# A change to a kernel

A Trainium2 kernel in raw Bass. Each change is traced through the code before it is run; then its result is given, and at the end why.

## The inputs

From the reference program:

~~~python
D_MODEL = 1024
BATCH = 1
SEQ = 1024
DEPTH = 2
N_MIXERS = 2
EXPAND = 2
D_INNER = EXPAND * D_MODEL
POOL_WINDOWS = (2, 4, 8, 16)
N_POOL_GROUPS = len(POOL_WINDOWS)
POOL_GROUP_DIM = D_INNER // N_POOL_GROUPS
SB_HEADS = 16
SB_QK_DIM = 64
SB_V_DIM = D_INNER // SB_HEADS
SB_QK_WIDTH = SB_HEADS * SB_QK_DIM
Q_BLOCK = 128
RMS_EPS = 1e-6
N_POOL_LAYERS = (DEPTH + 1) // 2
N_SB_LAYERS = DEPTH // 2
DEPTH_2 = 1
CHUNK = 64
N_MIXERS_2 = 3
N_LAYERS_A = len(range(0, DEPTH_2, N_MIXERS_2))
N_LAYERS_B = len(range(1, DEPTH_2, N_MIXERS_2))
N_LAYERS_C = len(range(2, DEPTH_2, N_MIXERS_2))
D_FF = 4 * D_MODEL
CONV_W = 4
GDN_DK = 128
GDN_DV = 128
GDN_HEADS = D_MODEL // GDN_DK
GDN_QK = GDN_HEADS * GDN_DK
GDN_V = GDN_HEADS * GDN_DV
GDN_CONV_CH = 2 * GDN_QK + GDN_V
GDN_IN = GDN_CONV_CH + GDN_V + 2 * GDN_HEADS
S5_GROUP = 16
S5_GROUPS = D_MODEL // S5_GROUP
S5_STATE = 64
M2_INNER = 2 * D_MODEL
M2_HEAD_DIM = 64
M2_HEADS = M2_INNER // M2_HEAD_DIM
M2_GROUPS = 8
def setup_inputs(seed=0):
    out = dict(first_inputs(seed))
    for name, value in second_inputs(seed + 1).items():
        if name != "x":
            out[name + "_2"] = value
    return out
def setup_inputs(seed=0):
    import zlib
    import numpy as np
    out = dict(_drawn_inputs(seed))
    spreads = {}
    factors = {'pool_scale': 4.441,
     'norm_mix_g_2': 3.075,
     'norm_mlp_g_2': 11.326,
     'gdn_o_norm_g_2': 17.82,
     'final_norm_g_2': 7.672}
    for name, (base, spread) in spreads.items():
        noise = np.random.default_rng([zlib.crc32(name.encode()), seed]).standard_normal(out[name].shape)
        drawn = base * np.exp(spread * noise) if base else spread * noise
        out[name] = __import__('jax').numpy.asarray(drawn.astype(out[name].dtype))
    for name, factor in factors.items():
        out[name] = (out[name] * factor).astype(out[name].dtype)
    return out
~~~

## The kernel

This version passes the check below. Parts that the changes do not touch are left out, as marked.

~~~python
import concourse.bass as bass
from concourse import mybir
from concourse.alu_op_type import AluOpType as ALU
from contextlib import ExitStack, contextmanager
import numpy as np
F32, F32R = mybir.dt.float32, mybir.dt.float32r
ACT = mybir.ActivationFunctionType
P = 128
S, D, DI = 1024, 1024, 2048
HALF = 512
KC, TT = D // P, S // P
GROUPS, WINDOWS = 4, (2, 4, 8, 16)
PAD = max(WINDOWS)
# ... lines 14 to 17 left out
    def add(self, k=1):
        self.n += k
        return self.value()
    def value(self, ahead=0):
        v = self.base + self.n + ahead
        assert v > 0 or self.turn is None
        return v if self.turn is None else self.turn * self.per + v
# ... lines 25 to 42 left out
def build(nc, t, out):
    ctx = ExitStack()
    with ctx:
        at = [16640]
        def place(name, shape, dt=F32, offset=None):
            size = int(np.prod(shape[1:])) * 4
            if offset is None:
                offset = at[0]
                at[0] += (size + 31) // 32 * 32
            assert offset + size <= 229344, (name, offset + size)
            return nc.alloc_sbuf_tensor_at(name, shape, dt, offset=offset)
        def sem(name):
            return ctx.enter_context(nc.semaphore(name))
        raw = [place(f"weights_raw_{s}", [P, KC * P]) for s in range(2)]
# ... lines 57 to 63 stand in the diff
        A_hi = place("state_a_hi", [P, KC, S], F32R)
        A_lo = place("state_a_lo", [P, KC, S], F32R)
        free0 = at[0]
# ... lines 67 to 98 left out
        hacc_o = place("stream_again", [P, KC, S])
# ... lines 100 to 102 left out
        out_nat = nc.alloc_sbuf_tensor_at("out_natural", [P, TT, D], F32, offset=free0 + KC * S * 4)
        KB = 1024
        a0, b0, tail0 = A_hi.manual_sbuf_range[0], free0 + KC * S * 4, free0 + 3 * KC * S * 4
        BLOCKS = ("b11", "b21", "b22", "t3", "t1", "t2", "t4")
        PRODUCTS = ("b11", "t2", "t3", "t1", "b21", "t4", "b22")
# ... lines 108 to 115 left out
        first_stage = nc.alloc_sbuf_tensor_at("relu_blocks_staged", [P, 3, 2, HALF], F32R, offset=a0 + 16 * KB)
        second_stage = nc.alloc_sbuf_tensor_at("relu_sums_staged", [P, 4, 2, HALF], F32R, offset=a0 + 32 * KB)
        first_stage_f, second_stage_f = (x[:, :, :, :].bitcast(F32) for x in (first_stage, second_stage))
        r_first = nc.alloc_sbuf_tensor_at("relu_first", [P, S], F32, offset=a0 + 28 * KB)
        down_hi = [nc.alloc_sbuf_tensor_at(f"down_weights_hi_{s}", [P, HALF], F32R, offset=a0 + (48 + 2 * s) * KB) for s in range(3)]
        down_lo_w = [nc.alloc_sbuf_tensor_at(f"down_weights_lo_{s}", [P, HALF], F32R, offset=a0 + (54 + 2 * s) * KB) for s in range(3)]
        WH = [x[:, :] for x in down_hi] + [x[:, c:c + HALF] for x in w_hi for c in (0, HALF)]
        WL = [x[:, :] for x in down_lo_w] + [x[:, c:c + HALF] for x in w_lo for c in (0, HALF)]
        row_sum = [nc.alloc_sbuf_tensor_at(f"down_weights_row_sum_{s}", [P, HALF], F32, offset=a0 + (60 + 2 * s) * KB) for s in range(2)]
# ... lines 125 to 133 stand in the diff
        x_sum = nc.alloc_sbuf_tensor_at("x_square_sum", [P, TT], F32, offset=pool_lo.manual_sbuf_range[0] + 3 * D * 4)
        pool_sum, pool_square = pool_hi.manual_sbuf_range[0] + 2 * S * 4, pool_lo.manual_sbuf_range[0] + 2 * S * 4
        pool_sum = nc.alloc_sbuf_tensor_at("pool_square_sum", [P, S], F32, offset=pool_sum)
        pool_square = [nc.alloc_sbuf_tensor_at(f"pool_square_{s}", [P, S], F32, offset=pool_square + s * S * 4) for s in range(2)]
# ... lines 138 to 145 left out
        vn, kd, Dm, QD, NT, X, XT, oT = (place(n, [P, TT, P]) for n in
# ... lines 147 to 172 left out
        psum = ctx.enter_context(nc.psum_tensor("banks", [P, 8, HALF], F32))
# ... lines 174 to 194 left out
        PRE = {n: i + 1 for i, n in enumerate(["ones", "zeros", "eps", "ab0", "ab1", "ax", "cl", "sp", "decay", "g", "G", "Gn", "bn", "gl", "dl", "neg"])}
        PRA = {n: i + 1 for i, n in enumerate(["alog", "exp", "ln", "beta", "kdec", "cd", "eg"])}
# ... lines 197 to 201 left out
        pool_chunk, pool_squared, pool_summed, pool_mean = sem("pool_chunk_final"), sem("pool_squared"), sem("pool_summed"), sem("pool_mean")
        mix_chunk, mix_squared, mix_summed, mix_mean = sem("mix_chunk_final"), sem("mix_squared"), sem("mix_summed"), sem("mix_mean")
# ... lines 204 to 211 stand in the diff
        p_pe, p_dve, p_act, p_pool = sem("prep_products"), sem("prep_vector"), sem("prep_scalar"), sem("prep_masked")
        row_landed, silu_in, silu_done, conv_step = sem("row_landed"), sem("silu_in"), sem("silu_done"), sem("conv_step")
# ... lines 214 to 220 left out
        down_done, down_copied, down_taken, down_added = sem("down_products"), sem("first_product_copied"), sem("down_products_taken"), sem("shared_sum_added")
# ... lines 222 to 232 left out
        class Events:
# ... lines 234 to 245 left out
            def did(self, name, ins):
                kind = 0 if (self.mine, 0) in EVENTS and name in EVENTS[self.mine, 0][1] else 1
                s, names = EVENTS[self.mine, kind]
                assert names[self.next[kind] % len(names)] == name, (name, names[self.next[kind] % len(names)])
                self.next[kind] += 1
                ins.then_inc(s, 1)
        HOPS = 34
        MEAN_BANK = 1
        DOWN = [(j, x) for x in PRODUCTS for j in (0, 1)] + [(j, x) for j in (2, 3) for x in PRODUCTS]
        DOWN_AT = {y: q for q, y in enumerate(DOWN)}
        TAKEN_AT = {y: n for n, y in enumerate(y for y in DOWN if y[1] != "b11")}
        SUMS_AT = {y: n for n, y in enumerate((j, s) for j, x in DOWN for s in {"b11": ("s1", "s3", "s2"), "b21": ("s4",)}.get(x, ()))}
# ... lines 258 to 265 stand in the diff
            lower, upper = slice(0, HALF), slice(HALF, 2 * HALF)
            return {"b11": first[:, lower], "t2": first[:, lower], "t3": second[:, lower], "t1": row_sum[j % 2][:, :],
                    "b21": first[:, upper], "t4": second[:, upper], "b22": first[:, upper]}[x]
# ... lines 269 to 278 left out
        EARLY = {10: (0,), 11: (1,)}
        def step_of(n):
# ... lines 281 to 287 stand in the diff
        w_in0, w_out0 = rows(t["pool_w_in"]), rows(t["pool_w_out"])
        w_grp = t["pool_w"].rearrange("a g (k p) n -> p (a g k) n", p=P)
# ... lines 290 to 295 left out
        def _(sp):
            def load_x(j):
                sp.dma_start(x_in[:, 2 * j:2 * j + 2, :], x_nat[:, 2 * j:2 * j + 2, :]).then_inc(x_landed[j], 16)
            def vec(dst, src, landed=consts_landed):
                sp.dma_start(dst, src, allow_slow_non_contiguous=True).then_inc(landed, 16)
# ... lines 301 to 311 left out
            def vec2(dst, src):
                sp.dma_start(dst, src, allow_slow_non_contiguous=True).then_inc(c_consts, 16)
# ... lines 314 to 334 left out
            vec(gains[:, 0, :], t["norm_g"][0].rearrange("(k p) -> p k", p=P), gain_landed)
# ... lines 336 to 339 left out
            load_x(3)
            vec(gains[:, 1, :], t["norm_g"][1].rearrange("(k p) -> p k", p=P))
# ... lines 342 to 348 stand in the diff
                load_pair(g + 1, 0)
            load_group(GROUPS - 1, True)
# ... lines 351 to 512 left out
            def store_blocks(n):
                for w, (ready, part, staged) in enumerate(((2, slice(0, 3), first_stage_f), (4, slice(3, 7), second_stage_f))):
                    sp.wait_ge(relu_lo, 4 * n + ready)
                    sp.dma_start(r_dram[part, :, n, :, :].rearrange("i p w n -> p i w n"), staged).then_inc(relu_stored[w], 16)
# ... lines 517 to 520 left out
            def load_block(g, x):
                for w, part in enumerate(block_parts(x)):
                    sp.dma_start(part.bitcast(F32), r_dram[BLOCKS.index(x), :, 4 * g:4 * g + 4, w, :]).then_inc(block_landed[x], 16)
# ... lines 524 to 546 left out
            load_block(0, "b21")
            store_blocks(15)
            for w, x in enumerate(("t4", "b22")):
                sp.wait_ge(relu_stored[w], 16 * 16)
                load_block(0, x)
            for g in range(4):
                for j, last in ((2, 0), (3, 1)):
                    sp.wait_ge(down_split_lo, N_DOWN * g + DOWN_AT[last, "b22"] + 1)
                    load_down(g, j)
                if g < 3:
                    for j, last in ((0, 2), (1, 3)):
                        sp.wait_ge(down_split_lo, N_DOWN * g + DOWN_AT[last, "b22"] + 1)
                        load_down(g + 1, j)
# ... lines 560 to 567 stand in the diff
        N_CONSTS = 11 + GROUPS * (PAD + 1)
        @block.gpsimd
        def _(pool):
            pool.memset(ident[:, :], 0.0).then_inc(consts_made, 1)
            pool.memset(mean_of[:, :], 1.0 / D).then_inc(consts_made, 1)
            pool.memset(eps_col[:, 0:1], EPS).then_inc(consts_made, 1)
            pool.memset(eps_col[:, 1:2], EPS * EPS).then_inc(consts_made, 1)
            pool.memset(eps_col[:, 2:3], 0.0).then_inc(consts_made, 1)
            pool.wait_ge(consts_made, 5)
            pool.affine_select(out=ident[:, :], in_=ident[:, :], compare_op=ALU.not_equal, fill=1.0, base=0,
# ... lines 578 to 602 left out
            def sum_squares(chunk, squared, summed, total, square):
                pool.wait_ge(chunk, 1)
                pool.memset(total[:, :], 0.0).then_inc(summed, 1)
                for c in range(KC - 1):
                    pool.wait_ge(squared, c + 1)
                    pool.wait_ge(summed, c + 1)
                    pool.tensor_tensor(total[:, :], total[:, :], square[c % len(square)][:, :], ALU.add).then_inc(summed, 1)
            for c in range(TT):
                pool.wait_ge(x_squared, c + 1)
                pool.tensor_tensor(x_diag[:, c, :], ident[:, :], x_sum[:, c:c + 1].to_broadcast([P, P]), ALU.mult).then_inc(x_diagonal, 1)
# ... lines 613 to 624 left out
            def weigh(n):
# ... lines 626 to 628 left out
                ins = pool.tensor_tensor(b, b, left[c][:, HALF - w + 1:HALF + 1], ALU.mult)
                if k == 1:
# ... lines 631 to 633 left out
                    ins = pool.tensor_copy(left[c][:, HALF:HALF + 1], left[c][:, HALF - w:HALF - w + 1])
                if k == 2:
# ... lines 636 to 638 left out
                    ins = pool.memset(left[c][:, HALF:HALF + 1], 1.0)
# ... lines 640 to 698 left out
            def invert_blocks():
# ... lines 700 to 702 left out
                for j in range(1, BLK - 1):
# ... lines 704 to 707 left out
                    pool.tensor_tensor(t, Xb[:, j + 1:, j:j + 1].to_broadcast([TT * P // BLK, below, j]),
                                       Xb[:, j:j + 1, 0:j].to_broadcast([TT * P // BLK, below, j]), ALU.mult).then_inc(block_step, 1)
# ... lines 710 to 735 left out
                ev.head = e
                head()
# ... lines 738 to 744 stand in the diff
            st_lo, sq, nd = Tally(), Tally(), Tally()
            ph, yh = Tally(), Tally()
            def gemm(kc, cols, rhs, ready=None):
# ... lines 748 to 750 left out
                for m in range(cols):
                    for h in range(2):
                        bank = half.fixed % 4
# ... lines 754 to 776 left out
            def first_part(slot, h, k):
                bank, at = 2 * slot + h, k * P
# ... lines 779 to 813 left out
            def pool_out_by_halves(rhs):
# ... lines 815 to 817 left out
                for r in range(2):
                    for m in range(2):
                        for h in range(2):
                            bank = (base + 2 * m + h) % 4
# ... lines 822 to 848 left out
            def gemm_part(part_tile, h, k0, k1, rhs, end=KC):
                slot, bank = part_tile % 2, half.fixed % 2
# ... lines 851 to 1049 left out
            def out2_tile(between):
# ... lines 1051 to 1053 left out
                for first, end in ((0, OUT_K), (OUT_K, KC)):
                    for h in range(2):
                        bank = (half.fixed + h) % 4
# ... lines 1057 to 1194 left out
            for h in range(2):
                for w in range(2):
                    slot, bank = (tile.fixed + w) % 2, half.fixed % 4
# ... lines 1198 to 1200 left out
                    for k in range(KC):
                        hi, lo = Bs(k, slice(h * HALF, h * HALF + HALF))
                        whi, wlo = w_hi[slot][:, k * P:k * P + P], w_lo[slot][:, k * P:k * P + P]
                        pe.matmul(psum[:, bank, :], whi, hi, start=(k == 0), stop=False)
                        pe.matmul(psum[:, bank, :], whi, lo, start=False, stop=False)
# ... lines 1206 to 1251 stand in the diff
                copied.add(4)
            down("first")
# ... lines 1254 to 1266 stand in the diff
            sdone, nd, npe = Tally(), Tally(), Tally()
            gi, pi, yi = Tally(), Tally(), Tally()
            def split_weights(done):
# ... lines 1270 to 1274 left out
                act.activation(w_hi[slot][:, :], raw[slot][:, :], ACT.Copy).then_inc(weights_hi, 1)
            def root(dst, mean, which):
                act.activation(dst, mean, ACT.Ln, bias=eps_col[:, which:which + 1]).then_inc(norm_act, 1)
                act.wait_ge(norm_act, nd.add())
                act.activation(dst, dst, ACT.Exp, scale=-0.5).then_inc(norm_act, 1)
# ... lines 1280 to 1284 left out
            for n in range(2 * KC):
                k, hs = n % KC, slice(n // KC * HALF, n // KC * HALF + HALF)
                act.wait_ge(x_copied, n + 1)
                act.activation(A_hi[:, k, hs], hacc[:, k, hs], ACT.Copy, scale=gains[:, 0, k:k + 1]).then_inc(state_hi, 1)
                if n % 2:
# ... lines 1290 to 1293 left out
                    act.activation(x_square[c % 2][:, :], x_in[:, c, :], ACT.Square, accum_out=x_sum[:, c:c + 1]).then_inc(x_squared, 1)
# ... lines 1295 to 1297 left out
            act.wait_ge(consts_landed, 16 * N_CONST_DMA)
            def group(last, first=False):
                for step in range(14):
# ... lines 1301 to 1308 left out
                    if step < 8 and step % 2 == 0:
                        act.wait_ge(pooled_in, pi.add())
                        act.activation(pool_hi[:, step // 2, :], win[0][:, PAD:], ACT.Copy).then_inc(pooled_hi_done, 1)
# ... lines 1312 to 1314 left out
                    elif step == 8 or step == 9:
                        for c in range(2):
# ... lines 1317 to 1319 left out
                            act.activation((yA_hi, pool_hi)[step - 8][:, c, :], gated[:, 2 * (step - 8) + c, :], ACT.Copy).then_inc(y_hi_done, 1)
                    if last and step == 9:
                        act.preload_act_table_set(LN_EXP)
                    for c in range(2 * (step - 10), 2 * (step - 10) + 2) if last and step >= 10 else ():
                        act.wait_ge(pool_chunk, c + 1)
                        act.activation(A_hi[:, c, :], hacc[:, c, :], ACT.Copy, scale=gains[:, 1, c:c + 1]).then_inc(state_hi, 1)
# ... lines 1326 to 1415 left out
            for c in range(KC):
# ... lines 1417 to 1420 left out
                for w in range(2):
                    if c >= 2:
                        act.wait_ge(mid_summed, 2 * c - 3 + w)
                    act.activation((squares_o if c else y_stage)[w][:, :], hacc_o[:, c, :], ACT.Square,
                                   scale=gains[:, 2, c:c + 1] if w else 1.0).then_inc(mid_squared, 1)
# ... lines 1426 to 1465 left out
            def norm_roots(which):
                squares = (qn, k_next)["qk".index(which)]
                for h in range(2):
                    ev.wait("pe", f"{which}_sum{h}")
                    ev.did(f"{which}_ln{h}", act.activation(squares[:, 4 * h:4 * h + 4, :].rearrange("p c n -> p (c n)"), psum[:, 7, :], ACT.Ln,
                                                            bias=eps_col[:, 0:1], scale=float(D)))
# ... lines 1472 to 1543 left out
            act.activation(kdec_s[:, :, :], kdec_s[:, :, :], ACT.Exp).then_inc(pre_act, 1)
            act.activation(cd_s[:, :, :], glast[:, :, :], ACT.Exp).then_inc(pre_act, 1)
            act.activation(eg_s[:, :, :], Gn[:, :, :], ACT.Exp).then_inc(pre_act, 1)
# ... lines 1547 to 1567 left out
            def next_state(i):
                c = CHUNK_ORDER[i]
                act.wait_ge(mix_chunk, i + 1)
                act.activation(B_hi[:, c, :], hacc_o[:, c, :], ACT.Copy, scale=gains[:, 4, c:c + 1]).then_inc(state_hi, 1)
                act.wait_ge(mix_summed, i + 1)
                act.activation(mix_square[:, :], hacc_o[:, c, :], ACT.Square).then_inc(mix_squared, 1)
            split_weights(halves.value())
            halves.add(8)
            for i in range(KC):
                next_state(i)
                if i in (2, 4, 5):
                    split_weights(halves.value())
# ... lines 1580 to 1587 stand in the diff
                    act.wait_ge(bank_full, halves.value(0 if b >= 5 else -1))
                if x == "b11":
                    act.wait_ge(down_landed[j % 2], came[j % 2].value(64 * over + 32 * (j // 2 + 1)))
                elif x == "t2":
                    act.wait_ge(down_sums, sums.value(N_SUMS * over + SUMS_AT[j, "s2"] + 1))
                elif x == "b22":
                    act.wait_ge(down_sums, sums.value(N_SUMS * over + SUMS_AT[j, "s4"] + 1))
                act.activation(WH[b % 7], down_source(j, x), ACT.Copy).then_inc(down_split_hi, 1)
# ... lines 1596 to 1598 left out
            root(inv[:, :], two_banks(4), 0)
            def up_pair(last=False):
# ... lines 1601 to 1604 left out
                if last:
                    halves.add(2)
                    for b in range(6):
                        down_weights_hi(b, True)
                act.wait_ge(relu_in, ri.add(2))
                act.activation(first_stage[:, 0, 0, :], r_first[:, 0:HALF], ACT.Copy).then_inc(relu_hi, 1)
                act.activation(first_stage[:, 1:3, 0, :], first_stage_f[:, 1:3, 1, :], ACT.Copy).then_inc(relu_hi, 1)
                for part in (0, 2):
                    act.wait_ge(relu_sums, rs.add(2))
                    act.activation(second_stage[:, part:part + 2, 0, :], second_stage_f[:, part:part + 2, 1, :], ACT.Copy).then_inc(relu_hi, 1)
            for n in range(4):
                up_pair()
            with turns(act, 2, [(tile, 8), (landed[0], 64), (landed[1], 64), (halves, 16), (ri, 8), (rs, 16)]):
                for n in range(4):
# ... lines 1619 to 1656 stand in the diff
            tile, half = Tally(), Tally()
            sth, npe, nact = Tally(), Tally(), Tally()
            gs, phd, yhd = Tally(), Tally(), Tally()
            def chain(ins):
                ins.then_inc(dve_step, 1)
# ... lines 1662 to 1666 left out
            def take():
                bank = half.fixed % 4
# ... lines 1669 to 1697 left out
            dve.wait_ge(consts_landed, 16 * N_CONST_DMA)
# ... lines 1699 to 1704 left out
            def group(g, last, first=False):
                for s in range(14):
                    if s >= 8 or s % 2 == 0:
                        split_weights()
                    if s < 8 and s % 2 == 0:
                        for h in range(2):
# ... lines 1711 to 1713 left out
                            ins = dve.tensor_tensor(xb[:, PAD + h * HALF:PAD + h * HALF + HALF], src, inv[:, h * HALF:h * HALF + HALF], ALU.mult)
# ... lines 1715 to 1717 left out
                        for d in range(4):
                            dst = win[d % 2]
# ... lines 1720 to 1727 left out
                        ins = dve.scalar_tensor_tensor(out=win[0][:, PAD:], in0=win[1][:, PAD:], scalar=win_inv[:, bass.ds(g, 1)],
# ... lines 1729 to 1734 left out
                    elif s < 8:
                        for h in range(2):
                            src = take()
                            ins = dve.tensor_tensor(gated[:, s // 2, h * HALF:h * HALF + HALF], src, inv[:, h * HALF:h * HALF + HALF], ALU.mult)
# ... lines 1739 to 1741 left out
                    elif s < 10:
                        if s == 8:
                            dve.wait_ge(gate_silu, gs.add(4))
                        for m in range(2):
                            c = 2 * (s - 8) + m
                            for h in range(2):
                                src = take()
                                dst = gated[:, c, h * HALF:h * HALF + HALF]
                                ins = dve.scalar_tensor_tensor(out=dst, in0=src, scalar=pscale[:, bass.ds(g * 4 + c, 1)], in1=dst, op0=ALU.mult, op1=ALU.mult)
# ... lines 1751 to 1753 left out
                    else:
                        for c in (2 * (s - 10), 2 * (s - 10) + 1):
                            for h in range(2):
                                src = take()
                                dst = hacc[:, c, h * HALF:h * HALF + HALF]
# ... lines 1759 to 1793 left out
            def take2():
                bank = half.fixed % 2
# ... lines 1796 to 1893 left out
            with turns(dve, 4, [(tile, 2), (half, 4), (ysh, 2), (back[0], 16), (back[1], 16)]) as i:
                for m in range(2):
# ... lines 1896 to 1900 left out
                    for h in range(2):
                        src = take()
                        dst = hacc_o[:, bass.ds(2 * i + m, 1), h * HALF:h * HALF + HALF].rearrange("p a n -> p (a n)")
                        dve.tensor_tensor(dst, dst, src, ALU.add).then_inc(bank_free, 1)
            for c in range(KC):
                split_weights()
                for h in range(2):
                    src = take()
                    dst = hacc_o[:, c, h * HALF:h * HALF + HALF]
# ... lines 1910 to 1952 left out
            did("sp", dve.tensor_tensor(sp8[:, :], sp8[:, :], gT8[:, :], ALU.max))
# ... lines 1954 to 1962 left out
            def tap(dst, i, which, done=conv_done):
# ... lines 1964 to 1967 left out
                else:
                    dve.wait_ge(conv_step, cst.value())
                    ins = dve.scalar_tensor_tensor(out=dst[:, :], in0=xc[:, i:i + S], scalar=w, in1=dst[:, :], op0=ALU.mult, op1=ALU.add)
# ... lines 1971 to 2030 left out
            def add_to(hacc, m, h, src):
                dst = hacc[:, m, h * HALF:h * HALF + HALF]
# ... lines 2033 to 2179 left out
            for i in range(5, KC):
# ... lines 2181 to 2183 left out
                dve.wait_ge(stream_back[c % 2], back[c % 2].add(16))
                take_chunk(i)
# ... lines 2186 to 2193 stand in the diff
                first, second = down_raw[j % 2]
                if x == "b11":
                    dve.tensor_tensor(row_sum[j % 2][:, :], second[:, 0:HALF], second[:, HALF:2 * HALF], ALU.add).then_inc(down_sums, 1)
                    dve.wait_ge(down_sums, sums.value(N_SUMS * over + SUMS_AT[j, "s1"] + 1))
                    dve.tensor_tensor(second[:, 0:HALF], first[:, 0:HALF], second[:, 0:HALF], ALU.subtract).then_inc(down_sums, 1)
                    dve.wait_ge(down_split_lo, rounded.value(b + 1))
                    dve.wait_ge(down_sums, sums.value(N_SUMS * over + SUMS_AT[j, "s3"] + 1))
                    dve.tensor_tensor(first[:, 0:HALF], row_sum[j % 2][:, :], first[:, 0:HALF], ALU.subtract).then_inc(down_sums, 1)
                elif x == "b21":
                    dve.wait_ge(down_split_lo, rounded.value(b + 1))
                    dve.tensor_tensor(first[:, HALF:2 * HALF], first[:, HALF:2 * HALF], first[:, 0:HALF], ALU.subtract).then_inc(down_sums, 1)
            split_weights()
            dve.wait_ge(norm_act, nact.add(2))
            def evict(w, h):
                src = take()
                hs = slice(h * HALF, h * HALF + HALF)
                dve.tensor_tensor(first_stage_f[:, 1 + h, 1, :] if w else r_first[:, hs], src, inv[:, hs], ALU.mult).then_inc(bank_free, 1)
# ... lines 2211 to 2214 left out
            def up_pair(first=False, last=False):
# ... lines 2216 to 2242 left out
                t3, t1, t2, t4 = (second_stage_f[:, s, 1, :] for s in range(4))
                if not first:
                    dve.wait_ge(relu_stored[1], rst.value())
                dve.tensor_tensor(t1, r12, r11, ALU.subtract).then_inc(relu_sums, 1)
                dve.tensor_tensor(t3, r22, r12, ALU.subtract).then_inc(relu_sums, 1)
                dve.wait_ge(relu_sums, rs.value(1))
                dve.tensor_tensor(t2, r22, t1, ALU.subtract).then_inc(relu_sums, 1)
                dve.wait_ge(relu_sums, rs.value(3))
                dve.tensor_tensor(t4, r21, t2, ALU.subtract).then_inc(relu_sums, 1)
                dve.wait_ge(relu_sums, rs.add(4))
                if last:
                    down_weights_lo(5)
# ... lines 2255 to 2258 left out
                for stage, stage_f, part in ((first_stage, first_stage_f, 1), (second_stage, second_stage_f, 0), (second_stage, second_stage_f, 2)):
                    dve.wait_ge(relu_hi, rh.add())
                    dve.tensor_tensor(stage[:, part:part + 2, 1, :], stage_f[:, part:part + 2, 1, :], stage_f[:, part:part + 2, 0, :], ALU.subtract).then_inc(relu_lo, 1)
# ... lines 2262 to 2264 left out
            with turns(dve, 2, [(tile, 8), (half, 16), (rin, 8), (rh, 16), (rs, 16), (rst, 64)]):
                for n in range(4):
# ... lines 2267 to 2284 stand in the diff
                    dve.tensor_tensor(u, v, bank, ALU.add).then_inc(down_taken, 1)
                    dve.wait_ge(down_taken, mine)
                    for c in (c12, c21):
                        dve.tensor_tensor(c, c, u, ALU.add).then_inc(down_added, 1)
                elif x == "t3":
                    dve.tensor_tensor(v, u, bank, ALU.add).then_inc(down_taken, 1)
# ... lines 2291 to 2326 stand in the diff
        'gdn_w_out_2', 'final_norm_g_2']
_OUTS = [((1, 1024, 1024), 'float32')]
# ... lines 2329 to 2344 left out
~~~

## The check

Each version is built for the chip and then run in the instruction-level simulator with its race detector on. The run must end, and the outputs must be finite and agree with the reference within bounds. A version can fail by a data race, a semaphore race, a deadlock, NaN or inf, wrong values, a read of memory that it has not written, or a refusal by the build. The simulator fills memory that was never written with NaN and refuses most reads of bytes that still belong to an earlier tile.

## Change 1, to the kernel above

~~~diff
--- before.py
+++ after.py
@@ -57,7 +57,7 @@
         w_hi = [place(f"weights_hi_{s}", [P, KC * P], F32R) for s in range(2)]
         w_lo = [place(f"weights_lo_{s}", [P, KC * P], F32R) for s in range(2)]
         inv = place("inv_rms", [P, S])
-        gains = place("norm_gains", [P, 6, KC])
+        gains = place("norm_gains", [P, 5, KC])
         ident = place("identity", [P, P])
         mean_of = place("mean_matrix", [P, P])
         eps_col = place("eps_column", [P, 3])
@@ -125,9 +125,11 @@
         down_raw = [[nc.alloc_sbuf_tensor_at(f"down_weights_raw_{s}", [P, KC * P], F32, offset=tail0 + 4 * s * KB) for s in range(2)], raw]
         first_product = [nc.alloc_sbuf_tensor_at(f"first_product_{s}", [P, HALF], F32, offset=tail0 + (8 + 4 * s) * KB) for s in range(2)]
         shared_sum = [nc.alloc_sbuf_tensor_at(f"shared_sum_{s}", [P, HALF], F32, offset=tail0 + (10 + 4 * s) * KB) for s in range(2)]
-        last_square = nc.alloc_sbuf_tensor_at("last_square", [P, S], F32, offset=tail0 + 12 * KB)
-        last_sum = nc.alloc_sbuf_tensor_at("last_square_sum", [P, S], F32, offset=inv.manual_sbuf_range[0])
-        inv_col = nc.alloc_sbuf_tensor_at("inv_rms_by_token", [P, TT], F32, offset=tail0 + 16 * KB)
+        last_square = nc.alloc_sbuf_tensor_at("last_square", [P, 4, P], F32, offset=tail0 + 12 * KB)
+        last_gain = nc.alloc_sbuf_tensor_at("last_gain_row", [P, KC, P], F32, offset=inv.manual_sbuf_range[0])
+        row_squares = nc.alloc_sbuf_tensor_at("row_squares_by_chunk", [P, TT, KC], F32, offset=tail0 + 16 * KB)
+        row_square = nc.alloc_sbuf_tensor_at("row_squares", [P, TT], F32, offset=tail0 + 16 * KB + 256)
+        inv_col = nc.alloc_sbuf_tensor_at("inv_rms_by_token", [P, TT], F32, offset=tail0 + 16 * KB + 288)
         mix_sum, mix_square = squares_o
         x_square = [nc.alloc_sbuf_tensor_at(f"x_square_{s}", [P, D], F32, offset=pool_lo.manual_sbuf_range[0] + s * D * 4) for s in range(2)]
         x_diag = nc.alloc_sbuf_tensor_at("x_square_sum_diagonal", [P, TT, P], F32, offset=pool_lo.manual_sbuf_range[0] + 2 * D * 4)
@@ -204,8 +206,8 @@
         mid_chunk, mid_squared, mid_summed, mid_mean, mid_means_joined = (sem(n) for n in
             ("mid_chunk_final", "mid_squared", "mid_summed", "mid_mean", "mid_means_joined"))
         conv_in_zeroed = sem("conv_in_zeroed")
-        last_chunk, last_squared, last_summed, last_mean = sem("last_chunk_final"), sem("last_squared"), sem("last_summed"), sem("last_mean")
-        last_scaled, last_turned, last_copied, last_root = sem("last_gained"), sem("last_turned"), sem("last_copied"), sem("last_root")
+        last_squared, last_summed, last_gain_landed = sem("last_squared"), sem("last_squares_summed"), sem("last_gain_landed")
+        last_turned, last_copied, last_root = sem("last_turned"), sem("last_copied"), sem("last_root")
         out_by_dve, out_by_act = sem("out_scaled_by_vector"), sem("out_scaled_by_scalar")
         blocks_saved, blocks_back, inverse_saved, x_blocks = sem("blocks_saved"), sem("blocks_back"), sem("inverse_saved"), sem("x_blocks")
         block_step, row_asked = sem("block_step"), sem("row_asked")
@@ -258,8 +260,18 @@
         DOWN_BANK = {"b11": 0, "b21": 0, "t2": 1, "t3": 2, "t4": 2, "t1": 3, "b22": 3}
         PAIR_IN_BANKS = {0: 3, 1: 1, 2: 0, 3: 2}
         LEAD, N_DOWN, N_TAKEN, N_SUMS = 6, len(DOWN), len(TAKEN_AT), len(SUMS_AT)
-        LAST_ORDER = (0, 4, 1, 5, 2, 6, 7, 3)
-        def down_bank(j, x):
+        DOWN_LAST = DOWN[:14] + [(j, x) for j in (2, 3) for x in ("b11", "t2", "t3", "b21", "t4")] + [(j, x) for x in ("t1", "b22") for j in (2, 3)]
+        LAST_AT = {y: n for n, y in enumerate(y for y in DOWN_LAST if y[1] != "b11")}
+        TURNS = {14: [(0, 0)], 15: [(4, 0)], 16: [(1, 0)], 17: [(5, 0)], 18: [(0, 1)], 19: [(2, 0)], 20: [(6, 0)], 21: [(4, 1)],
+                 22: [(1, 1), (5, 1)], 23: [(3, 0)], 24: [(7, 0)], 25: [(6, 1)], 26: [(7, 1)], 27: [(2, 1)], 28: [(3, 1)]}
+        TURN_AT = {y: n for n, y in enumerate(y for q in sorted(TURNS) for y in TURNS[q])}
+        def last_product(c, h):
+            return c % 4, (("b21", "b22"), ("t4", "t1"))[c // 4][h]
+        def down_list(kind):
+            return (DOWN_LAST, LAST_AT) if kind == "last" else (DOWN, TAKEN_AT)
+        def down_bank(j, x, kind="mid"):
+            if kind == "last" and j == 3 and x in ("t1", "b22"):
+                return DOWN_BANK["b11"]
             return 4 * (j == 1) + DOWN_BANK[x]
         def down_source(j, x):
             first, second = down_raw[j % 2]
@@ -281,7 +293,7 @@
             k, c = n % NS // 4, n % 4
             return k, c, HALF if k == 2 else c * P + P, (0, 1, 1)[k], (0, 1, 0)[k]
         H2 = SB_HEADS // 2 - 1
-        N_CONST_DMA = 6
+        N_CONST_DMA = 5
         x_nat = t["x"].rearrange("b (t p) d -> p (b t) d", p=P)
         def rows(w):
             return w.rearrange("a (k p) n -> p (a k) n", p=P)
@@ -342,7 +354,6 @@
             vec(gains[:, 2, :], t["norm_f"].rearrange("(k p) -> p k", p=P))
             vec(gains[:, 3, :], t["norm_mix_g_2"][0].rearrange("(k p) -> p k", p=P))
             vec(gains[:, 4, :], t["norm_mlp_g_2"][0].rearrange("(k p) -> p k", p=P))
-            vec(gains[:, 5, :], t["final_norm_g_2"].rearrange("(k p) -> p k", p=P))
             vec(pscale[:, :], t["pool_scale"][0].rearrange("(k p) -> p k", p=P))
             with turns(sp, GROUPS - 1, [(tile, 14)]) as g:
                 load_group(g)
@@ -560,8 +571,10 @@
                     for x in PRODUCTS:
                         sp.wait_ge(down_done, N_DOWN * g + DOWN_AT[3, x] + 1)
                         load_block(g + 1, x)
-            for by, n, c in ((out_by_dve, 1, 0), (out_by_act, 1, 5), (out_by_dve, 2, 1), (out_by_dve, 3, 2), (out_by_act, 2, 6),
-                             (out_by_dve, 4, 3), (out_by_act, 3, 7), (out_by_dve, 5, 4)):
+                if g == 0:
+                    sp.dma_start(last_gain[:, :, :].rearrange("p k n -> p (k n)"), t["final_norm_g_2"].partition_broadcast(P)).then_inc(last_gain_landed, 16)
+            for by, n, c in ((out_by_dve, 1, 0), (out_by_dve, 2, 1), (out_by_dve, 3, 2), (out_by_dve, 4, 3),
+                             (out_by_dve, 5, 4), (out_by_act, 1, 7), (out_by_dve, 6, 5), (out_by_dve, 7, 6)):
                 sp.wait_ge(by, n)
                 sp.dma_start(out_rows[:, c, :], out_nat[:, c, :]).then_inc(out_stored, 16)
             sp.wait_ge(out_stored, 16 * TT)
@@ -738,7 +751,6 @@
             ev.head = HEADS - 2
             head()
             sum_squares(mix_chunk, mix_squared, mix_summed, mix_sum, [mix_square])
-            sum_squares(last_chunk, last_squared, last_summed, last_sum, [last_square])
         @block.tensor
         def _(pe):
             tile, half = Tally(), Tally()
@@ -1206,46 +1218,59 @@
                         last = pe.matmul(psum[:, bank, :], wlo, hi, start=False, stop=(k == KC - 1))
                     last.then_inc(bank_full, 1)
             tile.add(2)
-            def turn_chunk(i):
-                c = LAST_ORDER[i]
-                pe.wait_ge(last_scaled, i + 1)
-                if i >= 2:
-                    pe.wait_ge(last_copied, i - 1)
-                for t in range(TT):
-                    last = pe.transpose(psum[:, 4 + 2 * (i % 2) + t // 4, (t % 4) * P:(t % 4) * P + P], hacc_o[:, c, t * P:t * P + P], ident[:, :])
+            def turn_half(c, h):
+                e = TURN_AT[c, h]
+                pe.wait_ge(down_taken, taken.value(LAST_AT[last_product(c, h)] + 1))
+                if e == 0:
+                    pe.wait_ge(down_taken, taken.value(LAST_AT[1, "b22"] + 1))
+                if e >= 4:
+                    pe.wait_ge(last_copied, e - 3)
+                for t in range(4):
+                    last = pe.transpose(psum[:, 4 + e % 4, t * P:t * P + P], hacc_o[:, c, (4 * h + t) * P:(4 * h + t + 1) * P], ident[:, :])
                 last.then_inc(last_turned, 1)
             split, landed, taken, copied = Tally(), Tally(), Tally(), Tally()
             def down(kind):
-                turn_at = {16: 0, 17: 1, 20: 2, 21: 3, 24: 4, 25: 5} if kind == "last" else {}
-                for q, (j, x) in enumerate(DOWN):
+                products, taken_at = down_list(kind)
+                for q, (j, x) in enumerate(products):
                     before = PAIR_IN_BANKS[j]
                     def wait_taken(pair, product):
-                        pe.wait_ge(down_taken, taken.value(TAKEN_AT[pair, product] + 1 - N_TAKEN * (pair == before and j < 2)))
+                        if pair == before and j < 2:
+                            pe.wait_ge(down_taken, taken.value(TAKEN_AT[pair, product] + 1 - N_TAKEN))
+                        else:
+                            pe.wait_ge(down_taken, taken.value(taken_at[pair, product] + 1))
                     pe.wait_ge(down_split_lo, split.value(q + 1))
                     if j == 0:
                         pe.wait_ge(block_landed[x], landed.value(32))
                     if kind == "first" and j == 0 and x in ("b11", "t2", "t3", "t1"):
                         pe.wait_ge(bank_free, half.value(1 + (DOWN_BANK[x] - half.fixed) % 4))
                     elif x in ("b11", "t3", "t1"):
-                        if kind != "first" or j != 1:
+                        if kind == "last" and (j, x) == (3, "t1"):
+                            wait_taken(3, "b21")
+                        elif kind == "last" and (j, x) == (2, "t1"):
+                            wait_taken(0, "b22")
+                        elif kind != "first" or j != 1:
                             wait_taken(before, {"b11": "b21", "t3": "t4", "t1": "b22"}[x])
                     elif x == "b21":
                         pe.wait_ge(down_copied, copied.value(j + 1))
                     elif x in ("t4", "b22"):
-                        pe.wait_ge(down_taken, taken.value(TAKEN_AT[j, {"t4": "t3", "b22": "t1"}[x]] + 1))
-                    bank, onto = down_bank(j, x), x in ("b21", "t4", "b22")
+                        pe.wait_ge(down_taken, taken.value(taken_at[j, {"t4": "t3", "b22": "t1"}[x]] + 1))
+                    bank, onto = down_bank(j, x, kind), x in ("b21", "t4", "b22")
                     blk_hi, blk_lo = block_parts(x)
                     for k in range(4):
+                        if kind == "last" and q == N_DOWN - 1 and k == 2:
+                            for y in TURNS[q]:
+                                turn_half(*y)
                         whi, wlo = WH[q % 7][:, k * P:k * P + P], WL[q % 7][:, k * P:k * P + P]
                         hi, lo = blk_hi[:, k, :], blk_lo[:, k, :]
                         pe.matmul(psum[:, bank, :], whi, hi, start=(k == 0 and not onto), stop=False, skip_group_check=True)
                         pe.matmul(psum[:, bank, :], whi, lo, start=False, stop=False, skip_group_check=True)
                         last = pe.matmul(psum[:, bank, :], wlo, hi, start=False, stop=(k == 3), skip_group_check=True)
                     last.then_inc(down_done, 1)
-                    if q in turn_at:
-                        if turn_at[q] == 1:
-                            pe.wait_ge(down_taken, taken.value(TAKEN_AT[1, "b22"] + 1))
-                        turn_chunk(turn_at[q])
+                    for y in TURNS.get(q, ()) if kind == "last" and q < N_DOWN - 1 else ():
+                        turn_half(*y)
+                if kind == "last":
+                    for y in TURNS[N_DOWN]:
+                        turn_half(*y)
                 split.add(N_DOWN)
                 landed.add(32)
                 taken.add(N_TAKEN)
@@ -1254,13 +1279,6 @@
             with turns(pe, 2, [(split, N_DOWN), (landed, 32), (taken, N_TAKEN), (copied, 4)]):
                 down("mid")
             down("last")
-            turn_chunk(6)
-            for part, x in enumerate((last_sum, last_square)):
-                pe.wait_ge(*((last_squared, KC) if part else (last_summed, KC)))
-                for c in range(TT):
-                    last = pe.matmul(psum[:, MEAN_BANK, c:c + 1], x[:, c * P:c * P + P], mean_of[:, 0:1], start=(part == c == 0), stop=(part == 1), skip_group_check=True)
-            last.then_inc(last_mean, 1)
-            turn_chunk(7)
         @block.scalar
         def _(act):
             tile, landed, halves = Tally(), [Tally(), Tally()], Tally()
@@ -1580,8 +1598,8 @@
                     halves.add(2)
             ri, rs = Tally(), Tally()
             prod, sums, came = Tally(), Tally(), [Tally(), Tally()]
-            def down_weights_hi(b, first=False):
-                over, (j, x) = b // N_DOWN, DOWN[b % N_DOWN]
+            def down_weights_hi(b, first=False, products=DOWN):
+                over, (j, x) = b // N_DOWN, products[b % N_DOWN]
                 if not first or b >= 7:
                     act.wait_ge(down_done, prod.value(b - 6))
                 elif b >= 3:
@@ -1619,38 +1637,50 @@
                     up_pair()
             for n in range(4):
                 up_pair(last=(n == 3))
-            def last_chunk_scaled(i):
-                c = LAST_ORDER[i]
-                act.wait_ge(last_chunk, i + 1)
-                act.wait_ge(last_summed, i + 1)
-                act.activation(last_square[:, :], hacc_o[:, c, :], ACT.Square).then_inc(last_squared, 1)
-                act.activation(hacc_o[:, c, :], hacc_o[:, c, :], ACT.Copy, scale=gains[:, 5, c:c + 1]).then_inc(last_scaled, 1)
+            def square_half(c, h):
+                e = TURN_AT[c, h]
+                act.wait_ge(last_turned, e + 1)
+                if e:
+                    act.wait_ge(last_squared, e)
+                bank = psum[:, 4 + e % 4, :]
+                if (c, h) == (3, 1):
+                    act.activation(last_square[:, :, :].rearrange("p t n -> p (t n)"), bank, ACT.Square).then_inc(last_squared, 1)
+                    return
+                for t in range(4):
+                    ins = act.activation(last_square[:, t, :], bank[:, t * P:t * P + P], ACT.Square, accum_out=row_squares[:, 4 * h + t, c:c + 1])
+                ins.then_inc(last_squared, 1)
+            def last_norm(h):
+                ts = slice(4 * h, 4 * h + 4)
+                act.wait_ge(last_summed, 1 + 2 * h)
+                act.activation(inv_col[:, ts], row_square[:, ts], ACT.Ln, bias=eps_col[:, 0:1], scale=1.0 / D).then_inc(last_root, 1)
+                act.wait_ge(last_root, 2 * h + 1)
+                act.activation(inv_col[:, ts], inv_col[:, ts], ACT.Exp, scale=-0.5).then_inc(last_root, 1)
             def down(kind):
-                scale_at = {13: 0, 14: 1, 15: 2, 16: 3, 21: 4, 22: 5} if kind == "last" else {}
-                for q, (j, x) in enumerate(DOWN):
+                products = down_list(kind)[0]
+                for q, (j, x) in enumerate(products):
                     if x == "b11":
                         act.wait_ge(down_done, prod.value(q + 1))
                         act.activation(first_product[j == 1][:, :], psum[:, down_bank(j, x), :], ACT.Copy).then_inc(down_copied, 1)
                     if kind != "last" or q + LEAD < N_DOWN:
-                        down_weights_hi(q + LEAD, kind == "first")
-                    if q in scale_at:
-                        last_chunk_scaled(scale_at[q])
+                        down_weights_hi(q + LEAD, kind == "first", products)
+                    if kind == "last" and q == 26:
+                        last_norm(0)
+                    for y in TURNS.get(q - 1, ()) if kind == "last" else ():
+                        square_half(*y)
                 for tally, per in ((prod, N_DOWN), (sums, N_SUMS), (came[0], 64), (came[1], 64)):
                     tally.add(per)
             down("first")
             with turns(act, 2, [(prod, N_DOWN), (sums, N_SUMS), (came[0], 64), (came[1], 64)]):
                 down("mid")
             down("last")
-            last_chunk_scaled(6)
-            last_chunk_scaled(7)
-            act.wait_ge(last_mean, 1)
-            act.activation(inv_col[:, :], psum[:, MEAN_BANK, 0:TT], ACT.Ln, bias=eps_col[:, 0:1]).then_inc(last_root, 1)
-            act.wait_ge(last_root, 1)
-            act.activation(inv_col[:, :], inv_col[:, :], ACT.Exp, scale=-0.5).then_inc(last_root, 1)
-            act.wait_ge(last_root, 2)
-            act.wait_ge(last_copied, KC)
-            for t in range(5, TT):
-                act.activation(out_nat[:, t, :].rearrange("p (k n) -> p k n", k=KC), hacc_o[:, :, t * P:t * P + P], ACT.Copy, scale=inv_col[:, t:t + 1]).then_inc(out_by_act, 1)
+            for q in (27, 28):
+                for y in TURNS[q]:
+                    square_half(*y)
+            last_norm(1)
+            act.wait_ge(last_root, 4)
+            act.wait_ge(last_copied, 16)
+            t = TT - 1
+            act.activation(out_nat[:, t, :].rearrange("p (k n) -> p k n", k=KC), hacc_o[:, :, t * P:t * P + P], ACT.Copy, scale=inv_col[:, t:t + 1]).then_inc(out_by_act, 1)
         @block.vector
         def _(dve):
             step = Tally()
@@ -2186,8 +2216,8 @@
                 next_rest(i)
             rin, rh, rs, rst = Tally(), Tally(), Tally(), Tally()
             prod, rounded, sums, copied, taken, added = Tally(), Tally(), Tally(), Tally(), Tally(), Tally()
-            def down_weights_lo(b):
-                over, (j, x) = b // N_DOWN, DOWN[b % N_DOWN]
+            def down_weights_lo(b, products=DOWN):
+                over, (j, x) = b // N_DOWN, products[b % N_DOWN]
                 src = down_source(j, x)
                 dve.wait_ge(down_split_hi, rounded.value(b + 1))
                 dve.tensor_tensor(WL[b % 7], src, WH[b % 7].bitcast(F32), ALU.subtract).then_inc(down_split_lo, 1)
@@ -2267,18 +2297,34 @@
                     up_pair()
             for n in range(4):
                 up_pair(last=(n == 3))
-            def copy_turned(i):
-                c, b = LAST_ORDER[i], 4 + 2 * (i % 2)
-                dve.wait_ge(last_turned, i + 1)
-                dve.tensor_copy(hacc_o[:, c, :], psum[:, b:b + 2, :].rearrange("p b n -> p (b n)")).then_inc(last_copied, 1)
-            def take_product(q):
-                j, x = DOWN[q]
+            def copy_turned(c, h):
+                e = TURN_AT[c, h]
+                dve.wait_ge(last_squared, e + 1)
+                dst = hacc_o[:, c, h * HALF:h * HALF + HALF].rearrange("p (t n) -> p t n", n=P)
+                dve.tensor_tensor(dst, psum[:, 4 + e % 4, :].rearrange("p (t n) -> p t n", n=P), last_gain[:, c:c + 1, :].to_broadcast([P, 4, P]), ALU.mult).then_inc(last_copied, 1)
+            def sum_rows(h):
+                ts = slice(4 * h, 4 * h + 4)
+                if h:
+                    dve.wait_ge(last_squared, 16)
+                    dve.tensor_reduce(row_squares[:, ts, 3:4], last_square[:, :, :], mybir.AxisListType.X, ALU.add).then_inc(last_summed, 1)
+                    dve.wait_ge(last_summed, 2)
+                else:
+                    dve.wait_ge(last_squared, TURN_AT[7, 0] + 1)
+                dve.tensor_reduce(row_square[:, ts], row_squares[:, ts, :], mybir.AxisListType.X, ALU.add).then_inc(last_summed, 1)
+            def scale_out(t):
+                if t % 4 == 0:
+                    dve.wait_ge(last_root, 2 + 2 * (t // 4))
+                    dve.wait_ge(last_copied, 16 if t else TURN_AT[7, 0] + 1)
+                dve.tensor_scalar(out_nat[:, t, :].rearrange("p (k n) -> p k n", k=KC), hacc_o[:, :, t * P:t * P + P], inv_col[:, t:t + 1], None, ALU.mult).then_inc(out_by_dve, 1)
+            def take_product(q, kind):
+                products, taken_at = down_list(kind)
+                j, x = products[q]
                 if x == "b11":
                     return
-                s, bank = int(j == 1), psum[:, down_bank(j, x), :]
+                s, bank = int(j == 1), psum[:, down_bank(j, x, kind), :]
                 c11, c12, c21, c22 = (hacc_o[:, j + 4 * m, h * HALF:h * HALF + HALF] for m in range(2) for h in range(2))
                 u, v = shared_sum[s][:, :], first_product[s][:, :]
-                mine = taken.value(TAKEN_AT[j, x] + 1)
+                mine = taken.value(taken_at[j, x] + 1)
                 dve.wait_ge(down_done, prod.value(q + 1))
                 if x == "t2":
                     dve.wait_ge(down_copied, copied.value(j + 1))
@@ -2291,36 +2337,39 @@
                     dve.wait_ge(down_taken, mine)
                     dve.tensor_tensor(c22, c22, v, ALU.add).then_inc(down_added, 1)
                 else:
-                    if x == "t1":
+                    if x in ("t1", "t4"):
                         dve.wait_ge(down_added, added.value(3 * ADDED_AT[j]))
                     c = {"t1": c22, "b21": c11, "t4": c21, "b22": c12}[x]
                     dve.tensor_tensor(c, c, bank, ALU.add).then_inc(down_taken, 1)
             ADDED_AT = {0: 2, 1: 2, 2: 3, 3: 4}
             def down(kind):
-                final_at = {12: (0, "b22", 2), 13: (1, "b22", 2), 20: (2, "b22", 2), 26: (3, "t4", 1), 27: (3, "b22", 1)} if kind == "last" else {}
-                copy_at = {17: 0, 18: 1, 21: 2, 22: 3, 25: 4, 26: 5} if kind == "last" else {}
                 for q in range(N_DOWN):
-                    take_product(q)
-                    if q in final_at:
-                        j, x, n = final_at[q]
-                        dve.wait_ge(down_taken, taken.value(TAKEN_AT[j, x] + 1))
-                        dve.sem_inc(last_chunk, n)
+                    take_product(q, kind)
                     if kind != "last" or q + LEAD < N_DOWN:
-                        down_weights_lo(q + LEAD)
-                    if q in copy_at:
-                        copy_turned(copy_at[q])
+                        down_weights_lo(q + LEAD, down_list(kind)[0])
+                    if kind == "last" and q == 26:
+                        scale_out(2)
+                    for y in TURNS.get(q - 1, ()) if kind == "last" else ():
+                        copy_turned(*y)
+                    if kind == "last" and q == 24:
+                        sum_rows(0)
+                    if kind == "last" and q == 25:
+                        scale_out(0)
+                        scale_out(1)
+                    if kind == "last" and q == 26:
+                        scale_out(3)
                 for tally, per in ((prod, N_DOWN), (rounded, N_DOWN), (sums, N_SUMS), (copied, 4), (taken, N_TAKEN), (added, 12)):
                     tally.add(per)
             down("first")
             with turns(dve, 2, [(prod, N_DOWN), (rounded, N_DOWN), (sums, N_SUMS), (copied, 4), (taken, N_TAKEN), (added, 12)]):
                 down("mid")
             down("last")
-            copy_turned(6)
-            copy_turned(KC - 1)
-            dve.wait_ge(last_copied, KC)
-            dve.wait_ge(last_root, 2)
-            for t in range(5):
-                dve.tensor_scalar(out_nat[:, t, :].rearrange("p (k n) -> p k n", k=KC), hacc_o[:, :, t * P:t * P + P], inv_col[:, t:t + 1], None, ALU.mult).then_inc(out_by_dve, 1)
+            copy_turned(2, 1)
+            sum_rows(1)
+            copy_turned(3, 1)
+            dve.wait_ge(last_copied, 16)
+            for t in range(4, TT - 1):
+                scale_out(t)
     return nc
 _INS = ['x', 'norm_g', 'pool_w_in', 'pool_w', 'pool_scale', 'pool_w_out', 'sb_w_in', 'sb_w_out', 'norm_f', 'norm_mix_g_2',
         'norm_mlp_g_2', 'mlp_w1_2', 'mlp_w2_2', 'gdn_w_in_2', 'gdn_conv_w_2', 'gdn_a_log_2', 'gdn_dt_bias_2', 'gdn_o_norm_g_2',
~~~

### Trace

1. The diff, in order.
 - `gains` shrinks from 6 rows to 5.
 - New SBUF views: `last_square` [P,4,P] at tail0+12K, `last_gain` over `inv`, `row_squares` at tail0+16K, `row_square` at +256, `inv_col` at +288.
 - Semaphores: `last_chunk`, `last_mean` and `last_scaled` go; `last_gain_landed` is new.
 - Tables: `DOWN_LAST`, `LAST_AT`, `TURNS`, `TURN_AT`; `down_bank` moves (3,t1) and (3,b22) to bank 0.
 - `N_CONST_DMA` goes 6 to 5 and one `vec` is removed.
 - sp: a broadcast DMA into `last_gain` at g == 0, and a new store order.
 - pool: the last `sum_squares` is removed.
 - pe: `turn_half` into banks 4 to 7, new waits, the mean matmuls removed.
 - act: `square_half` and `last_norm`, one output row block.
 - dve: `copy_turned` multiplies by the gain; `sum_rows`, `scale_out`, and a t4 wait on `down_added`.

2. Gains and constants. One `vec(gains[:, 5, :] ...)` leaves and `N_CONST_DMA` falls by one. `vec` adds 16 to `consts_landed` by default, so the count stays matched. No remaining line printed reads row 5. This closes.

3. Small views. `row_squares` takes 8*8*4 = 256 bytes, `row_square` 32 bytes at +256, `inv_col` 32 bytes at +288: no overlap among them. `last_square` is 4*128*4 = 2 KiB at tail0+12K, which is the same start as `first_product[1]` (8+4 = 12K). Does j == 1 still use that slot when squares begin? The first turn, e=0, waits for `LAST_AT[1, "b22"] + 1`, and the DVE wait on `down_added` before t1 and t4 follows the last read of v. The squares follow that turn. Closed by those lines.

4. Product order in the last pass. `DOWN_LAST` has 14 entries for j 0,1, then 14–18 = (2; b11,t2,t3,b21,t4), 19–23 the same for j=3, and 24 (2,t1), 25 (3,t1), 26 (2,b22), 27 (3,b22). That is 28 entries, matching `N_DOWN`. Bank 0 for (3,t1): it waits `wait_taken(3, "b21")`, so the bank's previous sum was taken. Bank 3 for (2,t1) waits for (0,b22). (3,b22) accumulates onto bank 0 after t1 is taken. (3,b11) waits (2,b21), (3,t3) waits (2,t4). Closed.

5. The t4 wait. `3 * ADDED_AT[j]` is 6 for j 0 and 1. Each j gives two adds at t2 and one at t3, so both t3 products give 6 before the first t4. At (2,t4) it asks for 9 and has 6+3. At (3,t4) it asks for 12 and has 12. No hang.

6. Turn numbering: e=0 at q=14, 3 at 17, 4 at 18, 7 at 21, 8 and 9 at 22, 10 at 23, 11 at 24, 12 at 25, 13 at 26, 14 at 27, 15 at 28. Bank 4+e%4. For e=4 the PE waits `last_copied` 1, which is the copy of e=0, done by DVE at q=15. For e=11 it waits 8, and e=7 is copied at q=22. For e=14, inside the last product, it waits 11 copies, and e=10 is copied at q=24; it also needs (2,b22), taken at q=26. For e=15 it waits 12 and (3,b22). Each comes from earlier work.

7. Square then copy. ACT waits `last_turned` e+1 before reading the bank; DVE waits `last_squared` e+1 before reading it; PE waits for the copy before e+4 writes it. The Trainium skill's PSUM page says that two engines in one bank and quadrant collide, reads against reads included. These three waits keep them apart.

8. Sums. `sum_rows(0)` waits for 12 squares, which covers all eight h=0 halves; it gives `last_summed` 1. `last_norm(0)` waits 1, gives `last_root` 2. `scale_out(0)` waits 2 on DVE at q=25, while ACT reaches `last_norm(0)` at q=26 without needing any later DVE product. `sum_rows(1)` makes 2 and 3, and `last_norm(1)` waits 3. The final `last_copied` 16 is the total of turns. Stores: DVE 7 blocks, t=0..6, ACT t=7, matching the sp list. No hang.

9. The gain row. Who writes `last_gain`? Only
 `sp.dma_start(last_gain[...], ...partition_broadcast(P)).then_inc(last_gain_landed, 16)`.
 Is the write safe against the old contents of `inv`? `inv` is read in `evict`, before the products; sp has waited `down_done` for products of g=0 by then, and those follow the evictions through the banks. That side closes.

10. The read side. DVE does
 `dve.wait_ge(last_squared, e + 1)`
 and then `dve.tensor_tensor(dst, psum..., last_gain[:, c:c + 1, :].to_broadcast(...), ALU.mult)`.
 Does anything lead from the DMA's completion to that read? `last_gain_landed` occurs twice in the diff: its creation and the `then_inc`. Being a new name, no unchanged line can wait on it. `last_squared` comes from ACT, which waits `last_turned`, `last_squared`, `last_summed`, `last_root`, `down_done`, `down_landed` and `down_sums`; PE waits on `down_taken`, `last_copied`, `down_split_lo`, `block_landed` and `down_copied`. None follows this DMA's completion.

11. Could a later DMA from sp stand for it? sp goes on to issue down weights and blocks for g=1 to 3, whose semaphores PE and ACT do wait on. The Trainium skill's DMA page says that two DMAs are not ordered even through the same engine, that completion is not FIFO per issuing engine, and that the ordering available is the completion semaphore. So a landed later load does not order the gain row's write. sp also never waits on it itself. The fault is real: an SBUF write and a read at e=0 with no edge between them, although in time the write very probably lands first.

12. `out_nat` at b0 is now written by `scale_out` from q=25 while the PE may still use the block of b22. The placement lines 108 to 115 are left out, so nothing is concluded.

13. Weighing: counts, banks and reductions agree, so no hang or wrong value is expected first. The missing wait on `last_gain_landed` holds on every schedule as an unordered pair and should be reported by the race detector at the first `copy_turned`.

Verdict before the run: it fails with a data race (chance of passing: 4 in 100).

### Result

The version passed the check. It also gave the right result on a Trainium2 chip.

## Why change 1 passed

A near version failed with a data race:

~~~text
PsumBankConflict: PSUM bank conflict (core 0): DVE READ(banks) and the earlier Activation READ(banks) both use PSUM bank 4, partitions 0-31, and nothing orders them: the earlier instruction is Activation instruction #1400 and engine DVE is only synchronized with Activation instructions through #1395.
Prior Instruction I-11629 : ACT Activation out=[dt.float32@last_square_138_set+384:[[512, 128], [1, 128]], dt.float32@row_squares_by_chunk_140_set+24:[[64, 128], [1, 1]]] in=[dt.float32@banks_set+2432:[[4096, 128], [1, 128]], 0, 1, 0] func=ActivationFunctionType.Square  update:S[last_squared]++1
[cut]
~~~

From that version to this one:

~~~diff
--- before.py
+++ after.py
@@ -1226,5 +1226,4 @@
                 if e >= 4:
                     pe.wait_ge(last_copied, e - 3)
-                    pe.wait_ge(last_squared, e - 3)
                 for t in range(4):
                     last = pe.transpose(psum[:, 4 + e % 4, t * P:t * P + P], hacc_o[:, c, (4 * h + t) * P:(4 * h + t + 1) * P], ident[:, :])
@@ -2301,5 +2300,5 @@
             def copy_turned(c, h):
                 e = TURN_AT[c, h]
-                dve.wait_ge(last_turned, e + 1)
+                dve.wait_ge(last_squared, e + 1)
                 dst = hacc_o[:, c, h * HALF:h * HALF + HALF].rearrange("p (t n) -> p t n", n=P)
                 dve.tensor_tensor(dst, psum[:, 4 + e % 4, :].rearrange("p (t n) -> p t n", n=P), last_gain[:, c:c + 1, :].to_broadcast([P, 4, P]), ALU.mult).then_inc(last_copied, 1)
@@ -2346,7 +2345,4 @@
             def down(kind):
                 for q in range(N_DOWN):
-                    if kind == "last" and q == N_DOWN - 1:
-                        for y in TURNS[q]:
-                            copy_turned(*y)
                     take_product(q, kind)
                     if kind != "last" or q + LEAD < N_DOWN:
@@ -2354,5 +2350,5 @@
                     if kind == "last" and q == 26:
                         scale_out(2)
-                    for y in TURNS.get(q, ()) if kind == "last" and q < N_DOWN - 1 else ():
+                    for y in TURNS.get(q - 1, ()) if kind == "last" else ():
                         copy_turned(*y)
                     if kind == "last" and q == 24:
@@ -2369,6 +2365,7 @@
                 down("mid")
             down("last")
+            copy_turned(2, 1)
+            sum_rows(1)
             copy_turned(3, 1)
-            sum_rows(1)
             dve.wait_ge(last_copied, 16)
             for t in range(4, TT - 1):
~~~

The weakest place is the gain row. `last_gain_landed` gets its `then_inc`, but nothing waits on it. The order comes indirectly. sp issues this DMA at g == 0, before the block loads for later rounds, and in the last pass PE does `pe.wait_ge(block_landed[x], landed.value(32))` before the first turn. `last_turned` and then `last_squared` carry that to DVE's read of `last_gain`.

The skill's DMA page supports this. Each engine's semaphore increment lands only after every earlier write from that SDMA engine, and a 128-partition load uses all 16. The full count of a later block load therefore covers the row. No message shows how the checker models this, so its acceptance on that ground is likely, not proven.

The near version let `copy_turned` wait only for `last_turned`. Its message names bank 4 and an ACT Square at banks+2432 (2048+384), writing `row_squares`+24. That is turn e=0, t=3, c=0. DVE read the same bank unordered. `dve.wait_ge(last_squared, e + 1)` puts the copy after the fourth square. PE's own wait on `last_squared` may then go, since `last_copied` implies it. The deciding rule is in the message and on the skill's PSUM page: two engines may not be in one bank and quadrant at once, reads included.

The trace in hindsight. The forecast was wrong. Step 11 failed: "So a landed later load does not order the gain row's write." It also counted the blocks for g=1 among the later loads, but `load_block(g + 1, x)` at g == 0 comes before the gain DMA, so only the blocks for g=2 and 3 follow it. It took the page's warning about a later DMA on one engine (k = 1) and applied it to loads over 128 partitions, which use 16. It did not use the same page's statement that the increment is a strongly ordered write behind all earlier writes of its engine. The printed `load_block`, with its destination across 128 partitions, the issue order on sp and the `block_landed` wait at j == 0 would have shown the path. Step 10 was right that the new semaphore has no waiter, but its list of PE waits included `block_landed` and dismissed it. Step 13 inherits the error. Step 7 found the real bank hazard and its closing waits correctly. Step 12 left `out_nat` open and named no fault. The recounts of turns, sums and products in steps 4, 5, 6 and 8 hold.

To carry over. When a new DMA's semaphore has no waiter, look for a later DMA from the same issuing engine that uses all 16 SDMA engines and whose full count the reader's chain awaits, before calling a race. When a second engine is added as reader of a PSUM bank, check that one reader waits for the other.
